# A change to a kernel

A Trainium2 kernel in Tile. Each change is traced through the code before it is run; then its result is given, and at the end why.

## The inputs

From the reference program:

~~~python
D_MODEL = 1024
BATCH = 1
SEQ = 1024
DEPTH = 1
N_META = 16
POOL_WIDTH = D_MODEL // 2
POOL_WINDOWS = (2, 4, 8, 16)
POOL_GROUP = POOL_WIDTH // len(POOL_WINDOWS)
N_HEADS = 8
HEAD_DIM = 64
ATTN_WIDTH = N_HEADS * HEAD_DIM
Q_BLOCK = 128
RMS_EPS = 1e-6
IN_SIZES = (POOL_WIDTH, POOL_WIDTH, ATTN_WIDTH, ATTN_WIDTH, ATTN_WIDTH, ATTN_WIDTH, N_HEADS, D_MODEL, D_MODEL)
N_IN = 2 * POOL_WIDTH + 4 * ATTN_WIDTH + N_HEADS + 2 * D_MODEL
kernel_name = "gated_pool_forgetting_attn_hybrid"
_drawn_inputs = setup_inputs
def setup_inputs(seed: int = 0) -> dict:
    key = jax.random.key(seed)
    ks = jax.random.split(key, 12)
    f0 = sum(IN_SIZES[:6])
    x = jax.random.normal(ks[0], (BATCH, SEQ, D_MODEL), jnp.float32)
    meta_tokens = jax.random.normal(ks[1], (N_META, D_MODEL), jnp.float32)
    norm_g = 1.0 + 0.02 * jax.random.normal(ks[2], (DEPTH, D_MODEL), jnp.float32)
    w_in = jax.random.normal(ks[3], (DEPTH, D_MODEL, N_IN), jnp.float32) * D_MODEL ** -0.5
    w_in = w_in.at[:, :, f0:f0 + N_HEADS].multiply(0.1)
    b_forget = (jnp.linspace(1.0, 6.0, N_HEADS, dtype=jnp.float32)[None, :]
                + 0.1 * jax.random.normal(ks[4], (DEPTH, N_HEADS), jnp.float32))
    pool_w = jax.random.normal(ks[5], (DEPTH, len(POOL_WINDOWS), POOL_GROUP, POOL_GROUP), jnp.float32) * POOL_GROUP ** -0.5
    pool_scale = 1.0 + 0.1 * jax.random.normal(ks[6], (DEPTH, POOL_WIDTH), jnp.float32)
    w_up_pool = jax.random.normal(ks[7], (DEPTH, POOL_WIDTH, D_MODEL), jnp.float32) * POOL_WIDTH ** -0.5
    w_up_attn = jax.random.normal(ks[8], (DEPTH, ATTN_WIDTH, D_MODEL), jnp.float32) * ATTN_WIDTH ** -0.5
    w_out = jax.random.normal(ks[9], (DEPTH, D_MODEL, D_MODEL), jnp.float32) * D_MODEL ** -0.5
    final_norm_g = 1.0 + 0.02 * jax.random.normal(ks[10], (D_MODEL,), jnp.float32)
    return {"x": x, "meta_tokens": meta_tokens, "norm_g": norm_g, "w_in": w_in,
            "b_forget": b_forget, "pool_w": pool_w, "pool_scale": pool_scale,
            "w_up_pool": w_up_pool, "w_up_attn": w_up_attn, "w_out": w_out,
            "final_norm_g": final_norm_g}
def setup_inputs(seed=0):
    import zlib
    import numpy as np
    out = dict(_drawn_inputs(seed))
    spreads = {}
    factors = {'meta_tokens': 5.035, 'norm_g': 6.331, 'final_norm_g': 2.922}
    for name, (base, spread) in spreads.items():
        noise = np.random.default_rng([zlib.crc32(name.encode()), seed]).standard_normal(out[name].shape)
        drawn = base * np.exp(spread * noise) if base else spread * noise
        out[name] = __import__('jax').numpy.asarray(drawn.astype(out[name].dtype))
    for name, factor in factors.items():
        out[name] = (out[name] * factor).astype(out[name].dtype)
    return out
~~~

## The kernel

This version passes the check below. Parts that the changes do not touch are left out, as marked.

~~~python
from contextlib import ExitStack
import concourse.bass as bass
import concourse.tile as tile
from concourse import mybir
from concourse._compat import with_exitstack
from concourse.masks import make_identity
F32 = mybir.dt.float32
F32R = mybir.dt.float32r
AF = mybir.ActivationFunctionType
ALU = mybir.AluOpType
AX = mybir.AxisListType
D = 1024
NM = 16
SEQ = 1024
L = NM + SEQ
KO = D // 128
H = 8
EPS = 1e-6
NEG = -1e30
KB = 128
NB = 9
KS = tuple(min(KB * b, L - KB) for b in range(NB))
OWN = L - KB * (NB - 1)
COL_U, COL_Z, COL_Q, COL_K, COL_V, COL_ZA = 0, 512, 1024, 1536, 2048, 2560
COL_F, COL_GP, COL_GA = 3072, 3080, 4104
PIECES = ((0, 384), (384, 768), (768, 1040))
HROW = 1088
PADS = {"lead": 32, "rest": 0}
HALVES = ((0, 512), (512, 1024))
PJ, PT = 3, 2
PACE = 1.67
LATENCY = 1800.0
LAT2 = 1600.0
LM1, LM2 = 1400.0, 3200.0
FIRST = 2200.0
NPH = 3
LAG = 2
NRC = 2
EVAC = (((0, 1),), ((0,), (1,)))
WARM = (4, 0)
def r32(ap):
    return ap.bitcast(F32)
def mm_ns(n):
    return max(n * 0.4219, 107.0)
@with_exitstack
def tile_hybrid_block(ctx, tc, x, meta, norm_g, w_in, b_forget, pool_w, pool_scale,
# ... lines 47 to 54 left out
    PS = bass.MemoryType.PSUM
    def fill_up(pool, name):
        if PADS[name]:
            pool.tile([128, PADS[name] // 4], F32, name=name, bufs=1)
    cst = ctx.enter_context(tc.tile_pool(name="cst", bufs=1))
    HX = ExitStack()
    hp = HX.enter_context(tc.tile_pool(name="hp", bufs=1, side="right"))
    fill_up(cst, "lead")
    wp = ctx.enter_context(tc.tile_pool(name="wp", bufs=2))
    gp = ctx.enter_context(tc.tile_pool(name="gp", bufs=13))
    stg = ctx.enter_context(tc.tile_pool(name="stg", bufs=2))
    sm = ctx.enter_context(tc.tile_pool(name="sm", bufs=2))
    fill_up(sm, "rest")
    A = ExitStack()
    ap_ = A.enter_context(tc.tile_pool(name="ap", bufs=1))
    at_ = A.enter_context(tc.tile_pool(name="at", bufs=1))
    dr = ctx.enter_context(tc.tile_pool(name="dr", bufs=1, space=bass.MemoryType.DRAM))
    pj = ctx.enter_context(tc.tile_pool(name="pj", bufs=PJ, space=PS))
    psT = ctx.enter_context(tc.tile_pool(name="psT", bufs=PT, space=PS))
    G_, P_ = ExitStack(), ExitStack()
    psG = G_.enter_context(tc.tile_pool(name="psG", bufs=1, space=PS))
    ctx.enter_context(tc.manual_schedule(engines={mybir.EngineType.PE}))
    ident = at_.tile([128, 128], F32, name="ident")
    make_identity(nc, ident)
    epsp = cst.tile([128, 1], F32, name="epsp")
    nc.vector.memset(epsp, -0.5)
    mask = at_.tile([KB, KB], F32, name="mask")
# ... lines 82 to 84 left out
    tail = at_.tile([KB, OWN], F32, name="tail")
# ... lines 86 to 90 left out
    own = at_.tile([KB, 1], F32, name="own")
# ... lines 92 to 94 left out
    negc = at_.tile([KB, NB, H], F32, name="negc")
    psc = cst.tile([128, 4], F32, name="psc")
    bfb = at_.tile([128, H], F32, name="bfb")
    def after(ins, prev):
        tc.add_manual_dep(ins.ins, prev.ins.name,
                          mybir.DependencyInfo(mybir.DependencyClass.NoSync, mybir.DependencyReason.DATA),
                          reason="order")
    def behind(ins, prev):
        tc.add_manual_dep(ins.ins, prev.ins.name,
                          mybir.DependencyInfo(mybir.DependencyClass.Sync, mybir.DependencyReason.DATA),
                          reason="wait")
    def rstd_of(ss):
        n = ss.shape[0]
        r = sm.tile([128, 1], F32, name="rstd", bufs=4)
        nc.gpsimd.tensor_scalar(r[:n], ss, EPS, None, op0=ALU.add)
        nc.gpsimd.tensor_tensor(r[:n], r[:n], epsp[:n], op=ALU.pow)
        return r
    hx = [[hp.tile([128, 4, HROW], F32R, name=f"{n}{j}")[:, :, :L] for n in ("hh", "hl")] for j in range(2)]
# ... lines 113 to 115 left out
    def pool_tt(out, x, y, op):
        for c in range(0, out.shape[-1], 256):
            ins = nc.gpsimd.tensor_tensor(out[:, c:c + 256], x[:, c:c + 256], y[:, c:c + 256], op=op)
        return ins
    def tt(out, x, y, op, eng):
        if eng is nc.gpsimd:
            pool_tt(out, x, y, op)
        else:
            eng.tensor_tensor(out, x, y, op=op)
    los = []
    def split_w(srcs, pool=None, tags=("wh", "wl")):
        raw = wp.tile([128, KO, 128], F32, name="raw")
# ... lines 128 to 131 left out
        hi = (pool or wp).tile([128, KO, 128], F32R, name="whi", tag=tags[0])
        lo = (pool or wp).tile([128, KO, 128], F32R, name="wlo", tag=tags[1])
# ... lines 134 to 139 left out
    def w_chunk(col, **kw):
        return split_w([w_in2[:, :, col:col + 128]], **kw)
    def g_mm3(ps, terms):
        seq = [(lh, rh) for lh, ll, rh, rl in terms] + [(lh, rl) for lh, ll, rh, rl in terms] + \
              [(ll, rh) for lh, ll, rh, rl in terms]
        n = ps.shape[-1]
        for i, (a, b) in enumerate(seq):
            nc.tensor.matmul(ps, a, b, start=(i == 0), stop=(i == len(seq) - 1))
            yield mm_ns(n)
    def g_proj(w, t0, t1):
        wh, wl = w
        ps = pj.tile([128, 512], F32, name="pj")[:, :t1 - t0]
        yield from g_mm3(ps, [(wh[:, k, :], wl[:, k, :], hh[k][:, t0:t1], hl[k][:, t0:t1]) for k in range(KO)])
        return ps
    def run(g):
        for _ in g:
            pass
    gb = [psG.tile([128, 512], F32, name=f"gb{j}") for j in range(2)]
    junk = gp.tile([128, D], F32, name="junk", tag="g")
    def norm_load(i):
        c0 = i * 128
        n = min(128, L - c0)
        xt = ap_.tile([128, D], F32, name="xt", tag="s", bufs=6)
        nc.sync.dma_start(xt[:n], meta if n < 128 else x2[c0:c0 + n, :])
        return xt
    def norm_stat(xt, n):
        ss = sm.tile([128, 1], F32, name="ss")
        nc.scalar.activation(junk[:n], xt[:n], AF.Square, scale=D ** -0.5, accum_out=ss[:n])
        return rstd_of(ss[:n])
    def norm_scale(xt, n, r):
        for j, (c0, c1) in enumerate(HALVES):
            nc.vector.scalar_tensor_tensor(xt[:n, c0:c1], xt[:n, c0:c1], r[:n], gb[j][:n],
                                           op0=ALU.mult, op1=ALU.mult)
    def norm_t(i0, xt, n, parts=(0, 1)):
        c0 = i0 * 128
        if n < 128:
            both = psT.tile([128, KO, n], F32, name="pt")
# ... lines 177 to 184 left out
        for j in parts:
            if (2 * i0 + j) % 3 == 2:
                pt = psG.tile([128, 4, 128], F32, name="pn")
            else:
                pt = psT.tile([128, 4, 128], F32, name="pt")
# ... lines 190 to 195 left out
    QA, KA, QL, V, VT, Y = {}, {}, {}, {}, {}, {}
    def rows(e):
        return slice(64 * e, 64 * e + 64), slice(64 - 64 * e, 128 - 64 * e)
    def zero_q(p):
        for e in range(2):
            nc.gpsimd.memset(r32(QL[p, e])[rows(e)[1]], 0.0)
    def alloc_q(p, zero=True):
        for e in range(2):
            QA[p, e] = gp.tile([128, SEQ], F32R, name="qa", tag="g")
            QL[p, e] = gp.tile([128, SEQ], F32R, name="ql", tag="g")
        if zero:
            zero_q(p)
    def alloc_k(p):
        for e in range(2):
            KA[p, e] = gp.tile([128, L], F32R, name="ka", tag="g")
    def keys_of(t0, t1):
        r = [(0, min(t1, SEQ) - t0, t0 + NM)]
        if t1 > SEQ:
            r.append((SEQ - t0, t1 - t0, 0))
        return [(slice(a, b), slice(d, d + b - a)) for a, b, d in r]
    def q_piece(p, w, c0, c1):
        ps = yield from g_proj(w, c0, c1)
        def hi(e, r):
            nc.scalar.activation(QA[p, e][r, c0:c1], ps[rows(e)[0]], AF.Copy, scale=0.125)
        def lo(e):
            a, _ = rows(e)
            nc.vector.scalar_tensor_tensor(QL[p, e][a, c0:c1], ps[a], 0.125, r32(QA[p, e][a, c0:c1]),
                                           op0=ALU.mult, op1=ALU.subtract)
        for group in EVAC[p > 0]:
# ... lines 225 to 228 left out
            for e in group:
                lo(e)
                if p:
                    hi(e, rows(e)[1])
    def k_piece(p, w, t0, t1):
        ps = yield from g_proj(w, t0, t1)
        for group in EVAC[p > 0]:
            for e in group:
                a, o = rows(e)
                for c, d in keys_of(t0, t1):
                    nc.scalar.activation(KA[p, e][a, d], ps[a, c], AF.Copy)
            for e in group:
                a, o = rows(e)
                for c, d in keys_of(t0, t1):
                    nc.vector.tensor_tensor(KA[p, e][o, d], ps[a, c], r32(KA[p, e][a, d]), op=ALU.subtract)
    def v_piece(p, w, t0, t1):
        ps = yield from g_proj(w, t0, t1)
        for c, d in keys_of(t0, t1):
            nc.scalar.activation(VT[p][:, d], ps[:, c], AF.Copy)
    def v_alloc(p):
        for e in range(2):
            V[p, e] = ap_.tile([KB, NB, 2, 64], F32R, name="V", bufs=3)
    def v_blocks(p, *parts):
        pt = pj.tile([128, 4, 2, 64], F32, name="pj")
# ... lines 253 to 266 left out
    def f_q(p):
        w = w_chunk(COL_Q + p * 128)
        alloc_q(p)
        for c0, c1 in HALVES:
            yield from q_piece(p, w, c0, c1)
    def f_k(p):
        w = w_chunk(COL_K + p * 128)
        alloc_k(p)
        for c0, c1 in PIECES:
            yield from k_piece(p, w, c0, c1)
    def f_v(p):
        w = w_chunk(COL_V + p * 128)
        VT[p] = gp.tile([128, L], F32, name="vt", tag="g")
        v_alloc(p)
        for c0, c1 in PIECES:
            yield from v_piece(p, w, c0, c1)
            if c0:
                yield from v_blocks(p, {384: (1, 3), 768: (3, 6)}[c0])
    spill, stores, evacs = {}, [], []
    def f_raw(key, col):
        w = w_chunk(col)
        dt = dr.tile([128, SEQ], F32, name=f"sp_{key[0]}{key[1]}")
        spill[key] = dt
        for c0, c1 in HALVES:
            ps = yield from g_proj(w, c0, c1)
            st = stg.tile([128, 512], F32, name="st")
            evacs.append(nc.scalar.activation(st, ps, AF.Copy))
            stores.append(nc.sync.dma_start(dt[:, c0:c1], st))
    def f_u(g):
        w = w_chunk(COL_U + g * 128)
        dt = dr.tile([128, L], F32, name=f"sp_u{g}")
        spill["u", g] = dt
        for c0, c1 in PIECES:
            ps = yield from g_proj(w, c0, c1)
            st = stg.tile([128, 512], F32, name="st")[:, :c1 - c0]
            nc.scalar.activation(st, ps, AF.Copy)
            for c, d in keys_of(c0, c1):
                last = nc.sync.dma_start(dt[:, d], st[:, c])
            stores.append(last)
    class Fill:
        def __init__(self):
            self.must, self.free, self.debt, self.now, self.cur, self.last = [], [], 0.0, 0, None, None
        def add(self, name, g, gate=0, apart=False):
            self.must.append((name, g, gate, apart))
        def add_free(self, g):
            self.free.append(("free", g, 0, False))
        def _step(self):
# ... lines 314 to 323 left out
            except StopIteration:
                self.last, self.cur = self.cur[0], None
                return 0.0
        def pull(self, ns):
            self.debt += ns
            while self.debt > 0:
                c = self._step()
                if c is None:
                    self.debt = 0.0
                    return
                self.debt -= c
        def until(self, *names):
            while any(m[0] in names for m in self.must) or (self.cur is not None and self.cur[0] in names):
                assert self._step() is not None
            self.debt = min(self.debt, 0.0)
        def drain(self):
            while self._step() is not None:
                pass
    F = Fill()
    SM = ExitStack()
    SM.enter_context(tc.manual_schedule())
    onesr = ap_.tile([128, 128], F32R, name="onesr", tag="neg", bufs=2)
    nc.vector.memset(r32(onesr), 1.0)
    grow = gp.tile([1, D], F32, name="grow", tag="g")
# ... lines 348 to 350 left out
    warm = psG.tile([128, 4, 128], F32, name="pn")
    def warm_up(n):
        for _ in range(n):
            nc.tensor.matmul(warm, onesr, onesr[:, None, :].to_broadcast([128, 4, 128]), start=True, stop=True)
# ... lines 355 to 358 left out
    def load_raw(col, pool=None, tag="raw", parts=1):
        raw = (pool or wp).tile([128, KO, 128], F32, name="raw", tag=tag)
        for k in range(0, KO, KO // parts):
            nc.sync.dma_start(raw[:, k:k + KO // parts], w_in2[:, k:k + KO // parts, col:col + 128])
        return raw
    def split_hi(raw, pool, tag):
        hi = pool.tile([128, KO, 128], F32R, name="whi", tag=tag)
        nc.scalar.activation(hi, raw, AF.Copy)
        return hi
    def split_lo(raw, hi, pool, tag):
        lo = pool.tile([128, KO, 128], F32R, name="wlo", tag=tag)
        nc.gpsimd.tensor_tensor(lo, raw, r32(hi), op=ALU.subtract)
        return hi, lo
# ... lines 372 to 377 left out
    def ntok(i):
        return min(128, L - 128 * i)
# ... lines 380 to 383 left out
    wq = [wp.tile([128, KO, 128], F32R, name=n, tag=t) for n, t in (("whi", "wh"), ("wlo", "wl"))]
# ... lines 385 to 397 left out
    for t0, t1 in ((0, 256), (256, 512), (512, 768), (768, L)):
        todo += [("q", t0, min(t1, SEQ)), ("k", t0, t1), ("v", t0, t1)]
    for n, (kind, t0, t1) in enumerate(todo):
# ... lines 401 to 412 left out
        if n == 0:
            hv_ = split_hi(rv, gp, "g")
            wv = split_lo(rv, hv_, gp, "g")
            VT[0] = gp.tile([128, L], F32, name="vt", tag="g")
# ... lines 417 to 422 left out
        if n == 4:
            wf = at_.tile([128, KO, H], F32, name="wf", bufs=1)
            nc.sync.dma_start(wf, w_in2[:, :, COL_F:COL_F + H])
        if n == 8:
            wfs = at_.tile([128, KO, 2 * H], F32R, name="wfs", bufs=1)
# ... lines 428 to 432 left out
    psS = P_.enter_context(tc.tile_pool(name="psS", bufs=2, space=PS, reuse_waits="tile"))
    psO = P_.enter_context(tc.tile_pool(name="psO", bufs=1, space=PS, reuse_waits="tile"))
# ... lines 435 to 437 left out
    def gates():
        fT = gp.tile([16, L], F32, name="fT", tag="g")
        tri = gp.tile([KB, 2, KB], F32, name="tri", tag="g")
# ... lines 441 to 443 left out
        for t0, t1 in PIECES:
            ps = pj.tile([128, 512], F32, name="pj")
# ... lines 446 to 451 left out
        pt = psT.tile([128, 512], F32, name="pt")
        for b in range(NB):
            nc.tensor.transpose(pt[:, b * 16:(b + 1) * 16], fT[:, KS[b]:KS[b] + KB], ident[:16, :16])
        fz = sm.tile([KB, 384], F32, name="fz", bufs=1)
        z, lf, u, d, one = [fz[:, n * NB * H:(n + 1) * NB * H].rearrange("p (b h) -> p b h", h=H) for n in range(5)]
        car = at_.tile([KB, NB, H], F32, name="car", bufs=1)
# ... lines 458 to 475 left out
        nc.vector.tensor_scalar(lf[:, NB - 1, :], lf[:, NB - 1, :], own, None, op0=ALU.mult)
        F.pull(8 * LATENCY)
        pc = psT.tile([128, 512], F32, name="pt")
        lff = lf.rearrange("p b h -> p (b h)")
# ... lines 480 to 484 left out
        nc.vector.tensor_tensor(negc, car, pc[:KB, :NB * H].rearrange("p (b h) -> p b h", h=H), op=ALU.add)
        F.pull(LATENCY)
    pw = wp.tile([128, KO, 128], F32, name="raw")[:, :4]
    nc.sync.dma_start(pw, pool_w[0].rearrange("g c d -> c g d"))
    pwh = sm.tile([128, 4, 128], F32R, name="pwh", bufs=1)
    pwl = sm.tile([128, 4, 128], F32R, name="pwl", bufs=1)
    exps, dves = [], []
    sums = dr.tile([16, 128, 16], F32, name="sums")
    recs = dr.tile([256, 32], F32, name="recs")
    for p in range(4):
        for n in ("y", "y2"):
            spill[n, p] = dr.tile([128, SEQ], F32, name=f"sp_{n}{p}")
    TD = {n: dr.tile([512, 512], F32, name=f"td{n}") for n in (1, 2, 3, 4, 5)}
    WB = {"11": w_out[0][:512, :512], "12": w_out[0][:512, 512:], "21": w_out[0][512:, :512], "22": w_out[0][512:, 512:]}
    GS = {n: dr.tile([512, 768], F32, name=f"gs{n}") for n in (1, 2, 3, 4, 5)}
    GB = {f"{r + 1}{c + 1}": (w_in[0][512 * r:512 * r + 512, z:z + 512], w_in[0][512 * r:512 * r + 512, g:g + 256])
          for r in range(2) for c, (z, g) in enumerate(((COL_ZA, COL_GA + 512), (COL_Z, COL_GA + 768)))}
    for j in range(4, 8):
        spill["ga", j] = dr.tile([128, SEQ], F32, name=f"sp_ga{j}")
    HS = {n: dr.tile([512, 512], F32, name=f"hs{n}") for n in ("11", "22", "l11", "l22", "A", "B", "C", "X")}
    accs = []
    def hblock(d, blk):
        r, c = int(blk[0]) - 1, int(blk[1]) - 1
        return r32(d[c][:, :, 512 * r:512 * r + 512])
    def rows_of(t):
        return t.rearrange("(k p) c -> p k c", p=128)
    def put(dst, src):
        after(nc.sync.dma_start(dst, src), stores[-1])
    def put_g(dst, src):
        put(dst[:, :512], src[0])
        put(dst[:, 512:], src[1])
    def add(dst, src):
        d, r = [t.rearrange("r c -> (r c)").rearrange("(p m) -> p m", m=2048) for t in (dst, src)]
        behind(nc.gpsimd.dma_start(d, r, accum_op=ALU.add, max_dma_last_dim=8192), trs[-1])
    trs = []
    def put_h(n):
        put(rows_of(HS[n]), hblock(hh4, n))
        put(rows_of(HS["l" + n]), hblock(hl4, n))
    def put_neg(blk, k, *dsts):
        t = ap_.tile([128, 512], F32, name="neg", bufs=2)
        after(nc.scalar.activation(t, hblock(hh4, blk)[:, k], AF.Copy, scale=-1.0), exps[-1])
        for c in range(0, 512, 256):
            sub = nc.gpsimd.tensor_tensor(t[:, c:c + 256], t[:, c:c + 256], hblock(hl4, blk)[:, k, c:c + 256],
                                          op=ALU.subtract)
            after(sub, accs[-1])
        for d in dsts:
            put(HS[d][128 * k:128 * k + 128], t)
    def n21(k):
        put_neg("21", k, "X", "A")
    def n12(k):
        put_neg("12", k, "C")
    def add_y(p):
        d, r = [spill[n, p].rearrange("(p k) c -> p (k c)", k=2) for n in ("y", "y2")]
        behind(nc.gpsimd.dma_start(d, r, accum_op=ALU.add, max_dma_last_dim=8192), trs[-1])
    SUMS = {
# ... lines 540 to 555 left out
    def sums_of(i):
        for fn, *args in SUMS.get(i, []):
            fn(*args)
    GSRC = [GB["11"], GB["21"], GS[2], GS[1], GB["22"], GS[3], GS[4]]
    def gsrc(n, q):
        if n in (2, 3, 5, 6):
            return GSRC[n][:, {"a": 0, "b": 256, "g": 512}[q]:][:, :256]
        return GSRC[n][1] if q == "g" else GSRC[n][0][:, 256 * (q == "b"):][:, :256]
    HSRC = [None, None, HS["B"], HS["A"], HS["C"], HS["X"], HS["22"]]
    class Unit:
        def __init__(self, p, e, half):
            self.p, self.e, self.half = p, e, half
            self.q0 = 512 * half
            self.t0 = NM + self.q0
            self.nb = 5 if half == 0 else NB
            self.kb = [KB] * self.nb
            self.c0 = [max(0, b * KB - self.t0) for b in range(self.nb)]
            self.S, self.P = [], {}
        def a_steps(self):
            for b in range(self.nb):
                w = 512 - self.c0[b]
                yield w, 1.04 * w + 70, 2 * mm_ns(w), (lambda b=b: self.qk(b))
        def c_steps(self):
            for b in range(self.nb):
                w = 512 - self.c0[b]
                yield w, 1.75 * w + 130, 2 * mm_ns(w), (lambda b=b: self.soft(b))
        def qk(self, b):
            p, e, q0, t0, kb, c0 = self.p, self.e, self.q0, self.t0, self.kb[b], self.c0[b]
            h = 2 * p + e
            ka, qa, ql = KA[p, e], QA[p, e], QL[p, e]
            d1 = max(0, min(512, b * KB + KB - t0))
            own_keys = b == NB - 1
            if b == 0:
                self.m = psT.tile([KB, 512], F32, name="pt")
            m = self.m
            if b % 2 == 0:
                self.st = ap_.tile([KB, 2, 512], F32, name="S", tag="s", bufs=6)
            s = self.st[:, b % 2, :]
            self.S.append(s)
            ps = psS.tile([128, 512], F32, name="ps")
            k0 = KS[b]
            nc.tensor.matmul(ps[:kb, c0:], ka[:, k0:k0 + kb], qa[:, q0 + c0:q0 + 512], start=True, stop=False)
            nc.tensor.matmul(ps[:kb, c0:], ka[:, k0:k0 + kb], ql[:, q0 + c0:q0 + 512], start=False, stop=True)
            nb_ = negc[:kb, b, h:h + 1]
            f0 = max(d1, c0)
            if d1 > c0:
                j = t0 + c0 - b * KB
                mk = tail if own_keys else mask[:, j:j + d1 - c0]
                nc.vector.scalar_tensor_tensor(s[:kb, c0:d1], ps[:kb, c0:d1], nb_, mk, op0=ALU.add, op1=ALU.add)
            if f0 < 512:
                nc.scalar.activation(s[:kb, f0:], ps[:kb, f0:], AF.Identity, bias=nb_)
            S0 = self.S[0]
            if b == 0:
                nc.scalar.activation(m, S0, AF.Copy)
            else:
                nc.vector.tensor_tensor(m[:kb, c0:], m[:kb, c0:], s[:kb, c0:], op=ALU.max)
        def maxes(self, extra=0.0, hook=None):
            F.pull(LM1 + extra)
            mt = ap_.tile([KB, 512], F32, name="mt")
            tr = nc.vector.transpose(mt, self.m)
            if hook is not None:
                hook(tr)
            r, r2 = self.m[:, :16], self.m[:, 16:32]
            x, y, mx = [sm.tile([128, 16], F32, name=n) for n in ("mx", "my", "mz")]
# ... lines 620 to 626 left out
            self.pm = psT.tile([128, 512], F32, name="pt")
            nc.vector.transpose(self.pm, mx[:, :, None].to_broadcast([128, 16, 32]))
            F.pull(LM2)
        def soft(self, b):
            kb, c0 = self.kb[b], self.c0[b]
            s = self.S[b]
            if b == 0:
                self.po = psO.tile([128, 512], F32, name="po")
                self.acc = ap_.tile([KB, 512], F32, name="acc", bufs=2)
            nc.vector.tensor_tensor(s[:kb, c0:], s[:kb, c0:], self.pm[:kb, c0:], op=ALU.subtract)
            exps.append(nc.scalar.activation(s[:kb, c0:], s[:kb, c0:], AF.Exp))
            ph = ap_.tile([128, 512], F32R, name="ph", bufs=NPH)
            pl = ap_.tile([128, 512], F32R, name="pl", bufs=NPH)
            nc.scalar.activation(ph[:kb, c0:], s[:kb, c0:], AF.Copy)
            dves.append(nc.vector.tensor_tensor(pl[:kb, c0:], s[:kb, c0:], r32(ph[:kb, c0:]), op=ALU.subtract))
            self.P[b] = (ph, pl)
            acc, S0 = self.acc, self.S[0]
            if b == 1:
                if c0:
                    nc.gpsimd.tensor_copy(acc[:, :c0], S0[:, :c0])
                accs.append(nc.gpsimd.tensor_tensor(acc[:, c0:], S0[:, c0:], s[:, c0:], op=ALU.add))
            elif b > 1:
                accs.append(nc.gpsimd.tensor_tensor(acc[:kb, c0:], acc[:kb, c0:], s[:kb, c0:], op=ALU.add))
            if b >= LAG:
                self.av(b - LAG)
        def av(self, b):
            kb, c0 = self.kb[b], self.c0[b]
            v = V[self.p, self.e][:kb, b].rearrange("p j d -> p (j d)")
            for i, r in enumerate(self.P.pop(b)):
                nc.tensor.matmul(self.po[:, c0:], v, r[:kb, c0:], start=(b == 0 and i == 0),
                                 stop=(b == self.nb - 1 and i == 1))
        def finish(self):
            hr, lr = rows(self.e)
            po, acc = self.po, self.acc
            t = ap_.tile([128, 512], F32, name="t")
            if self.p == 3:
# ... lines 663 to 666 left out
            for n, part in (("y", hr), ("y2", lr))[:1 if self.p == 3 else 2]:
                nc.sync.dma_start(spill[n, self.p][hr, self.q0:self.q0 + 512], t[part])
            at = ap_.tile([KB, 512], F32, name="mt")
            after(nc.vector.transpose(at, acc), dves[-1])
            r = sm.tile([128, 16], F32, name="sr")
            nc.vector.tensor_reduce(r, at.rearrange("p (j b) -> p j b", b=32), axis=AX.X, op=ALU.add)
            nc.sync.dma_start(sums[4 * self.p + 2 * self.e + self.half], r)
    def merged(a, c):
        out_ = []
        for lst in (a, c):
            tot = sum(s[0] for s in lst) or 1
            acc = 0.0
            for s in lst:
                out_.append(((acc + 0.5 * s[0]) / tot, s))
                acc += s[0]
        for _, (w, dve, pe, f) in sorted(out_, key=lambda t: t[0]):
            f()
            F.pull(max(0.0, PACE * dve - pe))
    cols = {"gp": COL_GP, "ga": COL_GA, "za": COL_ZA, "zp": COL_Z}
    raws = [(n, j) for n, c in (("gp", 8), ("ga", 4)) for j in range(c)]
    for g in (3, 2, 1, 0):
# ... lines 688 to 690 left out
    def pair_fill(p):
        if p < 4:
            F.add(f"q{p}", f_q(p))
            F.add(f"k{p}", f_k(p))
            F.add(f"v{p}", f_v(p), 4 * p - 2)
            F.add(f"v{p}", v_blocks(p, (6, 9), (0, 1)), 4 * p - 2, apart=True)
# ... lines 697 to 699 left out
    def sums_at(i, tr):
        trs.append(tr)
        sums_of(i)
        if i % 4 == 1 and i > 1:
            add_y(i // 4 - 1)
    units = [Unit(p, e, half) for p in range(4) for e in range(2) for half in range(2)]
    merged(list(units[0].a_steps()), [])
    units[0].maxes(FIRST)
    for i, u in enumerate(units):
        nxt = units[i + 1] if i + 1 < 16 else None
        F.now = i
# ... lines 711 to 713 left out
        for b in range(u.nb - LAG, u.nb):
            F.pull(LATENCY)
            u.av(b)
        if i == 1:
            after(nc.scalar.activation(pwh, pw, AF.Copy), exps[-1])
            nc.gpsimd.tensor_tensor(pwl, pw, r32(pwh), op=ALU.subtract)
        if nxt is not None:
            nxt.maxes(hook=lambda tr: sums_at(i, tr))
        u.finish()
        if i == 13:
            g_raw0 = [gp.tile([128, 2, 512], F32, name="graw", tag="g") for _ in range(2)]
            for k in range(2):
                put(g_raw0[k], rows_of(GSRC[0][0])[:, 2 * k:2 * k + 2])
        if i == 14:
            g_w0 = [[gp.tile([128, 2, 512], F32R, name="gw0", tag="g") for _ in range(2)] for _ in range(2)]
            for k in range(2):
                after(nc.scalar.activation(g_w0[0][k], g_raw0[k], AF.Copy), exps[-1])
                for c in range(0, 2):
                    for h0 in (0, 256):
                        after(nc.gpsimd.tensor_tensor(g_w0[1][k][:, c, h0:h0 + 256], g_raw0[k][:, c, h0:h0 + 256],
                                                      r32(g_w0[0][k][:, c, h0:h0 + 256]), op=ALU.subtract), accs[-1])
        if nxt is not None and nxt.p != u.p:
            F.until(f"v{nxt.p}")
            pair_fill(nxt.p + 1)
    F.drain()
    last_dve = dves[-1]
    A.close()
    P_.close()
    bp = ctx.enter_context(tc.tile_pool(name="bp", bufs=1, reuse_waits="tile"))
    p8 = ctx.enter_context(tc.tile_pool(name="p8", bufs=3, space=PS, reuse_waits="tile"))
    def btile(name, dt=F32, tag="b"):
        return bp.tile([128, SEQ], dt, name=name, tag=tag, bufs=8)
    def bank():
        cnt[0] += 1
        return (pj if cnt[0] % 2 else p8).tile([128, 512], F32, name="pj")
    cnt = [0]
    ypl = {}
    def pool_mm(g):
        yh = hq.tile([128, SEQ], F32R, name="yh", tag="w")
        yl = hq.tile([128, SEQ], F32R, name="yl", tag="w")
        plh, pll = chains[g][1:]
        for c0, c1 in HALVES:
            ps = p8.tile([128, 512], F32, name="pj")
# ... lines 757 to 765 left out
    def attn_in(p):
        y = gp.tile([128, SEQ], F32, name="y", tag="g")
        nc.sync.dma_start(y, spill["y", p])
        Y[p] = y
    RC = {}
    def rc_in(p):
        RC[p] = rc = gp.tile([128, SEQ], F32, name="rc", tag="g")
        for e in range(2):
            rw = recs.rearrange("(h c) r -> h (c r)", h=H)[4 * e + p:4 * e + p + 1]
            nc.sync.dma_start(rc[rows(e)[0]], rw.to_broadcast([64, SEQ]))
    def attn_norm(p):
        nc.vector.tensor_tensor(Y[p], Y[p], RC[p], op=ALU.mult)
    def attn_out(p):
        nc.vector.tensor_tensor(Y[p], Y[p], za[p], op=ALU.mult)
        yh = hq.tile([128, SEQ], F32R, name="yah", tag="h")
        yl = hq.tile([128, SEQ], F32R, name="yal", tag="h")
        nc.scalar.activation(yh, Y[p], AF.Copy)
        nc.vector.tensor_tensor(yl, Y[p], r32(yh), op=ALU.subtract)
        ya.append((yh, yl))
    def pool_chain(g):
        u = U[g]
        win = 2 << g
        s, lo = u, 0
        step = 1
        bufs2 = [gp.tile([128, L], F32, name="s2", tag="g") for _ in range(2 if g else 1)]
        i = 0
        while step < win:
            n = bufs2[i % len(bufs2)]
            add = nc.vector.tensor_tensor(n[:, lo + step:], s[:, lo + step:], s[:, lo:L - step], op=ALU.add)
            if g == 3 and not i:
                after(add, last_dve)
            s, lo = n, lo + step
            step *= 2
            i += 1
            yield
        nc.vector.scalar_tensor_tensor(u[:, NM:], s[:, NM:], 1.0 / win, u[:, NM:], op0=ALU.mult, op1=ALU.subtract)
        chains[g] = [u]
        yield
    def pool_split(g):
        u = chains[g][0]
        plh, pll = [gp.tile([128, SEQ], F32R, name=n, tag="g") for n in ("plh", "pll")]
        nc.scalar.activation(plh, u[:, NM:], AF.Copy)
        nc.vector.tensor_tensor(pll, u[:, NM:], r32(plh), op=ALU.subtract)
        chains[g] += [plh, pll]
    fin = sm.tile([128, 384], F32, name="fin", tag="fz", bufs=1)
# ... lines 811 to 813 left out
    def sums_in():
        for p in range(4):
            nc.sync.dma_start(lall[32 * p:32 * p + 32],
                              sums[4 * p:4 * p + 4].rearrange("u (a r) j -> r u a j", r=32))
    def sums_out():
        nc.vector.tensor_reduce(rall.rearrange("p (u j) -> p u j", u=4), lall.rearrange("p u a j -> p u j a"),
                                axis=AX.X, op=ALU.add)
        nc.vector.reciprocal(rall, rall)
        nc.vector.transpose(fin[:, 320:], rall)
        nc.sync.dma_start(recs.rearrange("(b p) r -> p b r", p=128), rect)
    chains, ya, zp, za = {}, [], {}, {}
    raw_h, op_h, op_w, raw_w = {}, {}, {}, {}
    for n in range(2):
        op_h[n] = [[d[n][:, 2 * k:2 * k + 2, :512] for k in range(2)] for d in (hh4, hl4)]
    def pair_in(n, q):
        raw_w[n, q] = wp.tile([128, 4, 256], F32, name="graw", tag="raw")
        nc.sync.dma_start(raw_w[n, q], rows_of(gsrc(n, q)))
    def h_in(n):
        raw_h[n] = [wp.tile([128, 2, 512], F32, name="hraw", tag=t) for t in ("wh", "wl")]
        for k in range(2):
            nc.sync.dma_start(raw_h[n][k], rows_of(HSRC[n])[:, 2 * k:2 * k + 2])
    def w_split(e):
        n, i = e
        raw = raw_w[n, "aabbgg"[i]][:, :, 128 * (i % 2):][:, :, :128]
        op = bp.tile([128, 2, 4, 128], F32R, name="gw", tag="y", bufs=6)
        op_w[e] = op
        nc.scalar.activation(op[:, 0], raw, AF.Copy)
        if splits[0] % 3 == 2:
            nc.vector.tensor_tensor(op[:, 1], raw, r32(op[:, 0]), op=ALU.subtract)
        else:
            for k in (0, 2):
                nc.gpsimd.tensor_tensor(op[:, 1, k:k + 2], raw[:, k:k + 2], r32(op[:, 0, k:k + 2]), op=ALU.subtract)
        splits[0] += 1
    splits = [0]
    def h_split(n):
        op_h[n] = [[hq.tile([128, 2, 512], F32R, name="gh", tag="h") for _ in range(2)] for _ in range(2)]
        hi, lo = op_h[n]
        for k in range(2):
            nc.scalar.activation(hi[k], raw_h[n][k], AF.Copy, scale=-1.0 if n == 2 else 1.0)
        for k in range(2):
            if n == 2:
                nc.vector.scalar_tensor_tensor(lo[k], raw_h[n][k], -1.0, r32(hi[k]), op0=ALU.mult, op1=ALU.subtract)
            else:
                nc.vector.tensor_tensor(lo[k], raw_h[n][k], r32(hi[k]), op=ALU.subtract)
    def stat(n, i, p, k):
        if n == 0 and i < 4:
            return g_w0[p][k // 2][:, k % 2, i * 128:(i + 1) * 128]
        return op_w[n, i][:, p, k]
    ga_ = [pool.tile([128, 512], F32, name=n) for pool, n in ((pj, "pj"), (pj, "pj"), (pj, "pj"), (psT, "pt"))]
    gb_ = [pool.tile([128, 512], F32, name=n) for pool, n in ((p8, "pj"), (p8, "pj"), (p8, "pj"), (psT, "pt"))]
    T0_, T1_ = slice(0, 512), slice(512, 1024)
# ... lines 865 to 880 left out
    def keep(dst, ps):
        evacs.append(nc.scalar.activation(dst, ps, AF.Copy))
    def silu(z, ps, scale=1.0):
        evacs.append(nc.scalar.activation(z, ps, AF.Silu, scale=scale))
    def plus_(dst, ps, a=None):
        return nc.vector.tensor_tensor(dst, ps, dst if a is None else a, op=ALU.add)
    later = []
    def g_store(j, half, src):
        later.append((spill["ga", j][:, half], src))
    def g_flush():
        while later:
            nc.sync.dma_start(*later.pop(0))
    def stage():
        return stg.tile([128, 512], F32, name="st")
    def evict(e):
        n, i = e
        ps = onto[e]
        if i < 4:
# ... lines 899 to 910 left out
            elif n == 5:
                plus_(zp[i][:, T1_], ps)
                silu(zp[i][:, T1_], zp[i][:, T1_], -1.0)
            else:
                silu(za[i][:, T1_], ps)
            return
        x, r = [t[:, i - 4] for t in XE]
        if n == 0:
            keep(x, ps)
        elif n in (1, 6):
            st = stage()
            plus_(st, ps, x)
            g_store(i, T0_ if n == 1 else T1_, st)
        elif n == 2:
            plus_(x, ps)
        elif n == 3:
            keep(r, ps)
        elif n == 4:
            st = stage()
            plus_(st, ps, x)
            plus_(st, r)
            g_store(i + 2, T0_, st)
        else:
            plus_(x, ps)
            plus_(r, x)
            g_store(i + 2, T1_, r)
    for i in range(4):
        za[i], zp[i] = btile("za"), btile("zp")
    XE = [bp.tile([128, 2, 512], F32, name=n, tag="xe", bufs=2) for n in ("gx", "ge")]
    U = {}
    def u_in(g):
        U[g] = gp.tile([128, L], F32, name="u", tag="g")
        nc.sync.dma_start(U[g], spill["u", g])
    pairs = [(0, "g")] + [(n, q) for n in range(1, 7) for q in {5: "bag", 6: "gba"}.get(n, "abg")]
    pair_in(*pairs.pop(0))
    u_in(3)
    pair_in(*pairs.pop(0))
    h_in(2)
    u_in(2)
    run(pool_chain(3))
    M2 = ExitStack()
    M2.enter_context(tc.manual_schedule())
    sums_in()
    halves = {}
    def split_next(e):
        w_split(e)
        q = e[0], "aabbgg"[e[1]]
        halves[q] = halves.get(q, 0) + 1
        if halves[q] == 2 and pairs:
            pair_in(*pairs.pop(0))
    c0_ = pool_chain(0)
    def open_hq():
        nonlocal hq
        HX.close()
        hq = ctx.enter_context(tc.tile_pool(name="hq", bufs=8, side="right", reuse_waits="tile"))
    def pad_hq():
        hq.tile([128, SEQ], F32, name="wpad", tag="w")
        hq.tile([128, SEQ], F32, name="pad", bufs=1)
    def steps_of(g):
        return lambda: next(g, None)
    c2_, c1_ = pool_chain(2), pool_chain(1)
    hq = None
    before = {
        (1, 3): [open_hq, lambda: h_split(2), lambda: h_in(4), lambda: pad_hq()],
    }
    extra = {
        (0, 0): [lambda: u_in(1), lambda: u_in(0), lambda: h_in(3), sums_out],
        (0, 1): [steps_of(c2_)],
        (0, 2): [steps_of(c2_), steps_of(c2_)],
        (0, 3): [steps_of(c2_)],
        (0, 4): [steps_of(c1_)],
        (0, 5): [steps_of(c1_), steps_of(c1_)],
        (1, 0): [steps_of(c0_), lambda: attn_in(0)],
        (1, 1): [steps_of(c0_), lambda: attn_in(1), lambda: rc_in(0)],
        (1, 4): [lambda: h_split(3), lambda: h_in(5)],
        (1, 5): [lambda: rc_in(1), lambda: attn_in(2)],
        (2, 0): [lambda: attn_in(3)],
        (2, 2): [lambda: attn_norm(0)],
        (2, 4): [lambda: attn_norm(1)],
        (2, 5): [lambda: rc_in(2), lambda: rc_in(3)],
        (3, 1): [lambda: h_split(4), lambda: h_in(6)],
        (3, 3): [lambda: pool_split(3)],
        (3, 4): [lambda: attn_norm(2)],
        (3, 5): [lambda: pool_split(2)],
        (4, 1): [lambda: h_split(5)],
        (4, 3): [lambda: attn_norm(3)],
        (4, 5): [lambda: pool_split(1)],
        (5, 3): [lambda: h_split(6)],
        (5, 1): [lambda: pool_split(0)],
        (5, 0): [lambda: silu(za[0][:, T0_], za[0][:, T0_]), lambda: silu(za[1][:, T0_], za[1][:, T0_])],
        (5, 4): [lambda: silu(za[2][:, T0_], za[2][:, T0_]), lambda: silu(za[3][:, T0_], za[3][:, T0_])],
    }
    AH = 4
# ... lines 1004 to 1022 left out
    def up_weights(j, a):
        raw = wp.tile([128, 4, 128], F32, name="rawu", tag="raw")
        nc.sync.dma_start(raw, (wup_p, wup_a)[a][:, :, j * 128:(j + 1) * 128])
        wh = wp.tile([128, 4, 128], F32R, name="whu", tag="wh")
        wl = wp.tile([128, 4, 128], F32R, name="wlu", tag="wl")
        last = nc.scalar.activation(wh, raw, AF.Copy)
        nc.vector.tensor_tensor(wl, raw, r32(wh), op=ALU.subtract)
        return wh, wl, last
    def gate_row(j, a):
        t = btile("rl")
        nc.sync.dma_start(t, spill[("gp", "ga")[a], j])
        return t
    def up(j, a, ws, sg_, prev=None):
# ... lines 1036 to 1041 left out
        if a:
            G[j] = gp.tile([128, SEQ], F32, name="G", tag="g")
# ... lines 1044 to 1064 left out
    W = {}
    T_ = (slice(0, 512), slice(512, 1024))
    WSRC = [WB["11"], WB["21"], TD[2], TD[1], TD[3], WB["22"], TD[4]]
    def w_load(n, h):
        tag, bufs = ("xe", 2) if (2 * n + h) % 8 > 5 else ("y", 6)
        W[n, h] = bp.tile([128, 2, 512], F32, name="W", tag=tag, bufs=bufs)
        return nc.sync.dma_start(W[n, h], WSRC[n].rearrange("(k p) c -> p k c", p=128)[:, 2 * h:2 * h + 2])
    def wk(n, k):
        return W[n, k // 2][:, k % 2, :]
    def operand(tag):
        return [[hq.tile([128, 2, 512], F32R, name="op" + tag, tag=tag) for _ in range(2)] for _ in range(2)]
    def pick(op_, k, n):
        return op_[n][k // 2][:, k % 2, :]
    def split_op(op_, k, src, neg=False):
        h_ = pick(op_, k, 0)
        if neg:
            nc.scalar.activation(h_, src, AF.Copy, scale=-1.0)
            return nc.vector.scalar_tensor_tensor(pick(op_, k, 1), src, -1.0, r32(h_), op0=ALU.mult, op1=ALU.subtract)
        nc.scalar.activation(h_, src, AF.Copy)
        return nc.vector.tensor_tensor(pick(op_, k, 1), src, r32(h_), op=ALU.subtract)
    X3 = [gp.tile([128, 2, 512], F32, name="X3", tag="g") for _ in range(2)]
    def side(d, k, blk):
        r, c = {"11": (0, 0), "12": (0, 1), "21": (1, 0), "22": (1, 1)}[blk]
        return d[k + 4 * c][:, T_[r]]
    def s_first(k):
        tt(X3[k // 2][:, k % 2, :], side(G, k, "11"), side(G, k, "21"), ALU.subtract, nc.gpsimd)
    def s_second(k):
        tt(side(G, k, "21"), side(G, k, "22"), side(G, k, "21"), ALU.subtract, nc.vector)
        tt(side(G, k, "11"), side(G, k, "21"), side(G, k, "11"), ALU.add, nc.vector)
    def s_third(k, prev):
        for c in range(0, 512, 256):
            g12, g11 = [side(G, k, b)[:, c:c + 256] for b in ("12", "11")]
            behind(nc.gpsimd.tensor_tensor(g12, g11, g12, op=ALU.subtract), prev)
# ... lines 1098 to 1125 left out
    fgb = gp.tile([128, D], F32, name="fgb", tag="g")
# ... lines 1127 to 1131 left out
    bk = [pool.tile([128, 512], F32, name=n) for pool, n in
# ... lines 1133 to 1135 left out
    def prod(ps, A_, B_, i, start, c0=0, c1=512):
        n = 0
        for p, q in ((0, 0), (0, 1), (1, 0)):
            for k in range(4):
                nc.tensor.matmul(ps, pick(A_, k, p)[:, i * 128:(i + 1) * 128], pick(B_, k, q)[:, c0:c1],
                                 start=start and n == 0, stop=n == 11, skip_group_check=True)
                n += 1
    def plus(r, c0, ps):
        part = xr[r][:, c0:c0 + ps.shape[-1]]
        if c0 < 512:
            return part, nc.vector.tensor_tensor(part, ps, part, op=ALU.add)
        return part, nc.vector.tensor_tensor(part, part, ps, op=ALU.subtract)
    def gain(r, c0, c1, eng):
        tt(xr[r][:, c0:c1], xr[r][:, c0:c1], fgb[:, c0:c1], ALU.mult, eng)
    def arrive(r, c0, ps):
        part, add = plus(r, c0, ps)
        if r not in cnts:
            sss[r] = sm.tile([128, 4], F32, name="sso", bufs=8)
            tots[r] = sm.tile([128, 1], F32, name="sst", bufs=8)
# ... lines 1155 to 1157 left out
        sq = stg.tile([128, 512], F32, name="sq", tag="st")
# ... lines 1159 to 1165 left out
    def store(r, c):
        o, t = wp.tile([128, D], F32, name="o", tag=("wh", "wl")[r % 2]), tots[r]
        rr = slice(r * 128, (r + 1) * 128)
        nc.gpsimd.tensor_tensor(t, t, epsp, op=ALU.pow)
        (a0, a1), (b0, b1) = HALVES[c], HALVES[1 - c]
        after(nc.vector.scalar_tensor_tensor(o[:, a0:a1], xr[r][:, a0:a1], t, fgb[:, a0:a1],
                                             op0=ALU.mult, op1=ALU.mult), marks[-1][0])
        nc.sync.dma_start(o2[rr, a0:a1], o[:, a0:a1])
        after(nc.scalar.activation(o[:, b0:b1], xr[r][:, b0:b1], AF.Copy, scale=t), marks[-1][1])
        nc.scalar.dma_start(o2[rr, b0:b1], o[:, b0:b1])
    srcs = ["11", "12", "11", "21", None, "12", "22"]
    ops, lows = {0: (opA, opB)}, {}
    def prep(n):
        A_, B_ = operand("wh"[n % 2]), operand("wh"[n % 2])
# ... lines 1180 to 1224 left out
_INS = ['x', 'meta_tokens', 'norm_g', 'w_in', 'b_forget', 'pool_w', 'pool_scale',
        'w_up_pool', 'w_up_attn', 'w_out', 'final_norm_g']
_OUTS = [((1, 1024, 1024), 'float32')]
def kernel(**inputs):
# ... lines 1229 to 1235 left out
    for name in _INS:
        a = _np.ascontiguousarray(inputs[name])
        arrays[f"in_{name}_dram"] = a
        args.append(nc.dram_tensor(f"in_{name}_dram", a.shape, _mybir.dt.from_np(a.dtype), kind="ExternalInput").ap())
    for i, (shape, dtype) in enumerate(_OUTS):
        dt = _mybir.dt.from_np(_np.dtype(dtype))
        args.append(nc.dram_tensor(f"out_{i}_dram", shape, dt, kind="ExternalOutput").ap())
# ... lines 1243 to 1248 left out
~~~

## The check

Each version is built for the chip and then run in the instruction-level simulator with its race detector on. The run must end, and the outputs must be finite and agree with the reference within bounds. A version can fail by a data race, a semaphore race, a deadlock, NaN or inf, wrong values, a read of memory that it has not written, or a refusal by the build. The simulator fills memory that was never written with NaN and refuses most reads of bytes that still belong to an earlier tile. Tile gives a tile its slot at its first write; tiles of one tag take their slots in the order in which the code first writes them, while other ready work may be reordered; a deadlock over slots is found when the kernel is built.

## Change 1, to the kernel above

~~~diff
--- before.py
+++ after.py
@@ -28,10 +28,11 @@
 PADS = {"lead": 32, "rest": 0}
 HALVES = ((0, 512), (512, 1024))
 PJ, PT = 3, 2
-PACE = 1.67
+PACE = 1.0
 LATENCY = 1800.0
 LAT2 = 1600.0
-LM1, LM2 = 1400.0, 3200.0
+LM1, LM2 = 1400.0, 1800.0
+TAIL = 900.0
 FIRST = 2200.0
 NPH = 3
 LAG = 2
@@ -490,6 +491,7 @@
     pwl = sm.tile([128, 4, 128], F32R, name="pwl", bufs=1)
     exps, dves = [], []
     sums = dr.tile([16, 128, 16], F32, name="sums")
+    accd = dr.tile([128, 16, 512], F32, name="accd")
     recs = dr.tile([256, 32], F32, name="recs")
     for p in range(4):
         for n in ("y", "y2"):
@@ -574,11 +576,11 @@
         def a_steps(self):
             for b in range(self.nb):
                 w = 512 - self.c0[b]
-                yield w, 1.04 * w + 70, 2 * mm_ns(w), (lambda b=b: self.qk(b))
+                yield w, 1.05 * w + 165 + 300 * (b * KB + KB > self.t0), 2 * mm_ns(w), (lambda b=b: self.qk(b))
         def c_steps(self):
             for b in range(self.nb):
                 w = 512 - self.c0[b]
-                yield w, 1.75 * w + 130, 2 * mm_ns(w), (lambda b=b: self.soft(b))
+                yield w, 2.6 * w + 376, 2 * mm_ns(w), (lambda b=b: self.soft(b))
         def qk(self, b):
             p, e, q0, t0, kb, c0 = self.p, self.e, self.q0, self.t0, self.kb[b], self.c0[b]
             h = 2 * p + e
@@ -666,11 +668,7 @@
                 nc.scalar.activation(t, po, AF.Copy)
             for n, part in (("y", hr), ("y2", lr))[:1 if self.p == 3 else 2]:
                 nc.sync.dma_start(spill[n, self.p][hr, self.q0:self.q0 + 512], t[part])
-            at = ap_.tile([KB, 512], F32, name="mt")
-            after(nc.vector.transpose(at, acc), dves[-1])
-            r = sm.tile([128, 16], F32, name="sr")
-            nc.vector.tensor_reduce(r, at.rearrange("p (j b) -> p j b", b=32), axis=AX.X, op=ALU.add)
-            nc.sync.dma_start(sums[4 * self.p + 2 * self.e + self.half], r)
+            nc.sync.dma_start(accd[:, 4 * self.p + 2 * self.e + self.half], acc)
     def merged(a, c):
         out_ = []
         for lst in (a, c):
@@ -712,7 +710,7 @@
             F.until(f"q{nxt.p}", f"k{nxt.p}")
         merged(list(nxt.a_steps()) if nxt else [], list(u.c_steps()))
         for b in range(u.nb - LAG, u.nb):
-            F.pull(LATENCY)
+            F.pull(TAIL)
             u.av(b)
         if i == 1:
             after(nc.scalar.activation(pwh, pw, AF.Copy), exps[-1])
@@ -811,6 +809,18 @@
     lall = fin[:, :256].rearrange("p (u a j) -> p u a j", u=4, a=4)
     rall = fin[:, 256:320]
     rect = fin[:, 320:].rearrange("p (b r) -> p b r", b=2)
+    def acc_in(k):
+        nc.sync.dma_start(zp[k % 2].rearrange("p (u c) -> p u c", u=2), accd[:, 2 * k:2 * k + 2])
+    def acc_sum(k):
+        at = zp[2 + k % 2]
+        sall = XE[1][:, 0, :256].rearrange("p (u j) -> p u j", j=16)
+        nc.vector.transpose(at, zp[k % 2])
+        nc.vector.tensor_reduce(sall[:, 2 * k:2 * k + 2].rearrange("p u j -> p (u j)"),
+                                at.rearrange("p (j b) -> p j b", b=32), axis=AX.X, op=ALU.add)
+        if k + 2 < 8:
+            acc_in(k + 2)
+        if k == 7:
+            nc.sync.dma_start(sums.rearrange("u p j -> p u j"), sall)
     def sums_in():
         for p in range(4):
             nc.sync.dma_start(lall[32 * p:32 * p + 32],
@@ -944,13 +954,14 @@
     pairs = [(0, "g")] + [(n, q) for n in range(1, 7) for q in {5: "bag", 6: "gba"}.get(n, "abg")]
     pair_in(*pairs.pop(0))
     u_in(3)
+    acc_in(0)
+    acc_in(1)
     pair_in(*pairs.pop(0))
     h_in(2)
     u_in(2)
     run(pool_chain(3))
     M2 = ExitStack()
     M2.enter_context(tc.manual_schedule())
-    sums_in()
     halves = {}
     def split_next(e):
         w_split(e)
@@ -974,28 +985,30 @@
         (1, 3): [open_hq, lambda: h_split(2), lambda: h_in(4), lambda: pad_hq()],
     }
     extra = {
-        (0, 0): [lambda: u_in(1), lambda: u_in(0), lambda: h_in(3), sums_out],
-        (0, 1): [steps_of(c2_)],
-        (0, 2): [steps_of(c2_), steps_of(c2_)],
-        (0, 3): [steps_of(c2_)],
-        (0, 4): [steps_of(c1_)],
-        (0, 5): [steps_of(c1_), steps_of(c1_)],
-        (1, 0): [steps_of(c0_), lambda: attn_in(0)],
-        (1, 1): [steps_of(c0_), lambda: attn_in(1), lambda: rc_in(0)],
-        (1, 4): [lambda: h_split(3), lambda: h_in(5)],
-        (1, 5): [lambda: rc_in(1), lambda: attn_in(2)],
-        (2, 0): [lambda: attn_in(3)],
-        (2, 2): [lambda: attn_norm(0)],
-        (2, 4): [lambda: attn_norm(1)],
-        (2, 5): [lambda: rc_in(2), lambda: rc_in(3)],
+        (0, 0): [lambda: acc_sum(0), lambda: u_in(1), steps_of(c2_)],
+        (0, 1): [lambda: acc_sum(1), lambda: u_in(0), steps_of(c2_)],
+        (0, 2): [lambda: acc_sum(2), lambda: h_in(3), steps_of(c2_)],
+        (0, 3): [lambda: acc_sum(3), steps_of(c2_)],
+        (0, 4): [lambda: acc_sum(4), steps_of(c1_)],
+        (0, 5): [lambda: acc_sum(5), steps_of(c1_)],
+        (1, 0): [lambda: acc_sum(6), steps_of(c1_)],
+        (1, 1): [lambda: acc_sum(7), lambda: attn_in(0)],
+        (1, 2): [lambda: attn_in(1)],
+        (1, 4): [lambda: h_split(3), lambda: h_in(5), sums_in],
+        (1, 5): [lambda: attn_in(2)],
+        (2, 0): [sums_out, steps_of(c0_), lambda: attn_in(3)],
+        (2, 1): [steps_of(c0_)],
+        (2, 3): [lambda: rc_in(0), lambda: rc_in(1)],
+        (3, 0): [lambda: attn_norm(0)],
         (3, 1): [lambda: h_split(4), lambda: h_in(6)],
-        (3, 3): [lambda: pool_split(3)],
-        (3, 4): [lambda: attn_norm(2)],
+        (3, 2): [lambda: attn_norm(1)],
+        (3, 3): [lambda: pool_split(3), lambda: rc_in(2), lambda: rc_in(3)],
         (3, 5): [lambda: pool_split(2)],
         (4, 1): [lambda: h_split(5)],
-        (4, 3): [lambda: attn_norm(3)],
+        (4, 3): [lambda: attn_norm(2)],
         (4, 5): [lambda: pool_split(1)],
         (5, 3): [lambda: h_split(6)],
+        (5, 2): [lambda: attn_norm(3)],
         (5, 1): [lambda: pool_split(0)],
         (5, 0): [lambda: silu(za[0][:, T0_], za[0][:, T0_]), lambda: silu(za[1][:, T0_], za[1][:, T0_])],
         (5, 4): [lambda: silu(za[2][:, T0_], za[2][:, T0_]), lambda: silu(za[3][:, T0_], za[3][:, T0_])],
~~~

### Trace

1. Hunks in order.
   - Constants: `PACE`, `LM2` and new `TAIL`. They change only how much filler work `F.pull` emits.
   - `accd`, a DRAM tile [128, 16, 512].
   - `a_steps`/`c_steps`: new cost numbers, no operands.
   - `finish`: the transpose, reduce and `sums` store go, and one DMA of `acc` to `accd` comes.
   - Unit tail pull: `TAIL`.
   - `acc_in`, `acc_sum`: use `zp[0..3]` (bp tag "b", 8 slots) and `XE[1]` (tag "xe", 2 slots), and write `sums`.
   - `acc_in(0)`, `acc_in(1)` before M2; `sums_in` leaves that place.
   - `extra`: moves pool steps, `u_in(0)`, `h_in(3)`, `sums_in`, `sums_out`, `rc_in`, `attn_in` and `attn_norm`; touches gp tag "g" (13 slots).

2. Pacing. Could less filler break `stores[-1]` in `put`, or an `until`? For i=0, w sums to 3392 (next unit's a steps) and 1344 (c steps). The old pulls total about 16 us and the new about 13 us, plus the tail of `gates` (`8 * LATENCY` and more) and unit 0's maxes. `q1` and `k1` need about 21 us, and the first free item stores after about 4 us more. New cumulative pull by the first hook is about 35 us, so a store exists if the fill queue stood before `gates`. The `SUMS` table and `_step` are left out. `F.until(f"v{nxt.p}")` runs at i=4p-1, past gate 4p-2. Less pulling leaves more free items, and `F.drain()` finishes them before `A.close()`.

3. Is `acc` fully written when stored? Half 0 has t0=16. Block 1 has c0=112: `tensor_copy(acc[:, :c0], S0[:, :c0])` and the add on `[112:]` cover 512 columns on 128 partitions. Half 1 has t0=528 and c0=0 at b=1, so all columns are covered. Later blocks add in place. The DMA reads `acc` after GpSimd wrote it, a dependence Tile derives. With `bufs=2`, unit i+2's `acc` waits for unit i's DMA. The removed `after(..., dves[-1])` was only a NoSync ordering edge on the removed transpose. `dves` still feeds `last_dve`.

4. Arithmetic of the new sums. Formerly r[32a+i, j] = sum over b of acc[32a+b, 32j+i]. Now `zp[k % 2]` holds units 2k and 2k+1 side by side, 1024 columns. The vector transpose works in 32x32 blocks, and 512 is a multiple of 32, so no block straddles two units. `at` as (j b) gives 32 values: 16 for unit 2k, then 16 for 2k+1. The destination `sall[:, 2 * k:2 * k + 2]` flattened is 32 adjacent columns. k=0 fills units 0-1, k=3 fills 6-7, k=7 fills 14-15. The unit index 4p+2e+half is the same in `accd` and `sums`. The final DMA has [128, 16, 16] on both sides. The values match the old layout.

5. Recycling within the chain. `acc_in(0)` and `acc_in(1)` fill zp0 and zp1. `acc_sum(0)` transposes zp0 into zp2, reduces, then `acc_in(2)` rewrites zp0 after the transpose read it. `acc_sum(1)` uses zp1 and zp3; `acc_sum(2)` rewrites zp2 after its earlier reduce. At k=6 and 7 no load follows. Every wait points to earlier program text, so the sync and Vector queues do not form a cycle. Both operands are SBUF fp32, legal for Vector. The Trainium skill, "SBUF", bars other partitions except through dim 0; these patterns keep the partition first.

6. Do real gate results live in zp or XE[1] during this? The chain ends at (1, 1). Printed `evict`: for i>=4, x is `XE[0]` and r is `XE[1]`; `keep(r, ps)` happens at n=3. So `sall` is safe until `sums` is stored. For i<4, lines of `evict` are left out. The printed part has zp at n=5; the recurrence mirrored from x and r puts its first write at n=2, and products 0 and 1 come from `GB["11"]`, `GB["21"]`, the ZA columns. Nothing printed writes zp before (1, 1).

7. Slots of bp. Tag "b" has eight tiles, za and zp, in eight slots; the first-write order now begins with `zp[0]` and `zp[1]`, the count stays 8. Tag "xe" holds two tiles in two slots; `ge` is now written first. The later `rl` and `W` tiles need releases, but all za/zp uses lie before or beside them; part of that order is left out. The memory formerly belonged to ap and at, and `reuse_waits="tile"` with the pool opening after `A.close()` makes the loads wait.

8. RAW through DRAM. `sums_in` at (1, 4) follows the `sums` store at (1, 1). `sums_out` at (2, 0) writes `recs`, and `rc_in(0)` at (2, 3) follows. The Trainium skill, "DMA: Bandwidth & Descriptors", says that one queue does not order two DMAs and a completion wait is needed. `sums`, `accd` and `recs` are tiles of `dr`, so Tile sets those waits.

9. Pool generators. Steps: c2 needs 3+1=4, and gets (0,0) to (0,3). c1 needs 3, and gets (0,4), (0,5), (1,0). c0 needs 2, and gets (2,0), (2,1). Each `u_in` precedes its chain: U1 at (0,0), U0 at (0,1). All finish before `pool_split`, first at (3,3).

10. gp tag "g", 13 slots, in program order. At (0,1): g_w0 4, U 4, c2 buffers 2 = 10. At (2,0): U 4, Y 4, one s2 = 9. At (2,3): 8 + 2 RC = 10. (3,0) and (3,2) free both RC. At (3,3): 8+2 = 10, U3 freed gives 9, then RC2 and RC3 give 11. At (3,5): +2 = 13, U2 freed gives 12. At (4,3): `attn_norm(2)` frees RC2, 11. At (4,5): +2 = 13, U1 freed, 12.

11. Then at (5,1) `pool_split(0)` takes 2 more. Does RC3 still hold a slot, making 14? `attn_norm(3)` is at (5, 2). In numeric order it would come after (5, 1), and the Vector write of `pll` would wait for a slot that only a later Vector instruction frees. The order of the loads for n=5 is given by `{5: "bag", 6: "gba"}`. With "aabbgg"[i], "b" means i=2, 3 and "a" means i=0, 1, so n=5 loads the weights of 2 and 3 before those of 0 and 1. Taken as the issue order too, (5,2) precedes (5,1). RC3 is freed, leaving U0 1 + Y 4 + 6 = 11, plus 2 = 13. It fits exactly. The loop consuming `pairs` is left out, but its loads come in this order.

12. wp: `h_in(3)` at (0,2) takes the second slots of "wh" and "wl"; `h_in(4)` at (1,3) still follows `h_split(2)`. `h_split(3)` at (1,4) has its data. `attn_in(1)` at (1,2) needs only `add_y`. Every `attn_norm(p)` follows `rc_in(p)` and `attn_in(p)`; p=3 has rc at (3,3) and Y at (2,0).

13. Weighing. No certain fault appears. The riskiest access is the borrowed use of zp and `XE[1]`, closed by `keep(r, ps)` at n=3 and the chain's end at (1,1). Next is the exact fit of 13 gp slots, closed by the "bag" order. What remains is the left-out `evict` lines and the rotation of bp slots. The forecast is a pass.

Verdict before the run: it passes the check (chance of passing: 82 in 100).

### Result

The version passed the check.

## Why change 1 passed

A near version deadlocked:

~~~text
DeadlockException: Deadlock detected!
Tile pll_6001 (needed by I-6003, InstTensorTensor from kernel.py::806) is waiting for a slot of tag 'g' of pool 'gp' (bufs=13); all of that tag's slots are held by plh_5756, plh_5801, plh_5931, plh_6000, pll_5757, pll_5802, pll_5932, rc_5763, u_5299, y_5436, y_5454, y_5546, y_5572.
Tile pj_6085 (needed by I-6086, InstMatmult from kernel.py::148) is waiting for a slot of tag 'pj' (without tag= or offset=, a tile's tag is its name) of pool 'p8' (bufs=3); all of that tag's slots are held by pj_5192, pj_5193, pj_5194.
If the tiles on a line above must be live at the same time, raise bufs= for their tag or give some of them another tag.
[cut]
~~~

From that version to this one:

~~~diff
--- before.py
+++ after.py
@@ -491,5 +491,5 @@
     pwl = sm.tile([128, 4, 128], F32R, name="pwl", bufs=1)
     exps, dves = [], []
-    sums = dr.tile([128, 16, 16], F32, name="sums")
+    sums = dr.tile([16, 128, 16], F32, name="sums")
     accd = dr.tile([128, 16, 512], F32, name="accd")
     recs = dr.tile([256, 32], F32, name="recs")
@@ -821,9 +821,9 @@
             acc_in(k + 2)
         if k == 7:
-            nc.sync.dma_start(sums, sall)
+            nc.sync.dma_start(sums.rearrange("u p j -> p u j"), sall)
     def sums_in():
         for p in range(4):
             nc.sync.dma_start(lall[32 * p:32 * p + 32],
-                              sums[:, 4 * p:4 * p + 4].rearrange("(a r) u j -> r u a j", r=32))
+                              sums[4 * p:4 * p + 4].rearrange("u (a r) j -> r u a j", r=32))
     def sums_out():
         nc.vector.tensor_reduce(rall.rearrange("p (u j) -> p u j", u=4), lall.rearrange("p u a j -> p u j a"),
@@ -1009,8 +1009,8 @@
         (4, 5): [lambda: pool_split(1)],
         (5, 3): [lambda: h_split(6)],
+        (5, 2): [lambda: attn_norm(3)],
         (5, 1): [lambda: pool_split(0)],
         (5, 0): [lambda: silu(za[0][:, T0_], za[0][:, T0_]), lambda: silu(za[1][:, T0_], za[1][:, T0_])],
-        (5, 4): [lambda: silu(za[2][:, T0_], za[2][:, T0_]), lambda: silu(za[3][:, T0_], za[3][:, T0_]),
-                 lambda: attn_norm(3)],
+        (5, 4): [lambda: silu(za[2][:, T0_], za[2][:, T0_]), lambda: silu(za[3][:, T0_], za[3][:, T0_])],
     }
     AH = 4
~~~

The change could most easily have broken at the 13 slots of tag "g" in `gp`. By (4, 5) they hold U0, four Y tiles, six `plh`/`pll` tiles and RC3, which makes 12. `pool_split(0)` at (5, 1) needs two more, so one tile must be released first.

The line `(5, 2): [lambda: attn_norm(3)]` makes the last use of RC3. For n=5 the string "bag" loads the weights of i = 2, 3 before those of i = 0, 1, and (5, 2) comes before (5, 1). The count then drops to 11 and ends at exactly 13. The issuing loop is left out. The near run fits either order, since (5, 4) follows (5, 1) in both. The pass supports (5, 2) before (5, 1): in numeric order (5, 1) would meet the same 13 holders with RC3 still unread.

In the near version `attn_norm(3)` stood at (5, 4), after (5, 1). Its message lists four `plh`, three `pll`, one `rc`, one `u` and four `y`. These are 13 holders, and `pll_6001` is the fourteenth tile. The Vector write of that `pll` waits for `rc_5763`, whose only reader in the printed code is the later Vector multiply in `attn_norm(3)`. The `p8` line is likely a consequence, because banks wait for evictions behind that block.

The rule is stated under "The check": a tile takes its slot at its first write, and a cycle over slots is found at build. The two `sums` layout hunks keep the same values and do not bear on the deadlock.

On a chip. No chip run of this version is shown, and a pass in the simulator leaves that open.

The trace in hindsight. The forecast was right. Step 11 decided it: it asked whether RC3 makes 14, and closed that by the "bag" order. Its 11 plus 2 match the holder list of the near run once RC3 is removed and the waiting `pll_6001` is added. One figure is off: step 2 says "the new about 13 us", but the printed pulls for i=0 sum to about 12.3 us (7.3 merged, 1.8 tail, 3.2 in `maxes`). Step 2 leaned on the left-out `_step`, `SUMS` and `gates`. Step 6 guessed the first `zp` write at n=2 from left-out `evict` lines. Step 11 assumed that the left-out loop follows "bag". The pass settles, in the simulator, the doubts about `stores[-1]`, the borrowed `zp` and `XE[1]`, and the bp rotation.

To carry over. When uses of tiles are moved between entries of a step table like `extra`, walk the entries in issue order (not numeric here) and count the live tiles of the shared tag. Under `tc.manual_schedule`, check that each last reader comes before the first write on the same engine that needs its slot.
